# A change to a kernel

A Trainium2 kernel in Tile. Each change is traced through the code before it is run; then its result is given, and at the end why.

## The inputs

From the reference program:

~~~python
D_MODEL = 2048
BATCH = 1
SEQ = 256
DEPTH = 1
HEAD_DIM = 128
ATTN_GROUPS = ((128, 1), (512, 4), (2048, 16))
HEADS_PER_GROUP = 4
N_ATTN_HEADS = HEADS_PER_GROUP * len(ATTN_GROUPS)
ATTN_WIDTH = N_ATTN_HEADS * HEAD_DIM
ATTN_OUT_WIDTH = HEADS_PER_GROUP * HEAD_DIM
ROPE_THETA = 10000.0
POOL_WINDOWS = (2, 4, 8, 16)
POOL_GROUP_DIM = D_MODEL // 8
POOL_WIDTH = len(POOL_WINDOWS) * POOL_GROUP_DIM
N_MEM = 256
MEM_HEADS = 4
MEM_HEAD_DIM = D_MODEL // 8
MEM_WIDTH = MEM_HEADS * MEM_HEAD_DIM
N_BRANCHES = 3
IN_COLS = POOL_WIDTH + 3 * ATTN_WIDTH + MEM_WIDTH + N_BRANCHES * D_MODEL
D_FF = 5632
EPS = 1e-6
NEG = -1e30
kernel_name = "hybrid_gated_pool_dilated_mem_encoder"
_drawn_inputs = setup_inputs
def setup_inputs(seed: int = 0) -> dict:
    key = jax.random.key(seed)
    ks = iter(jax.random.split(key, 32))
    L = DEPTH
    def w(shape, fan_in):
        return jax.random.normal(next(ks), shape, jnp.float32) * fan_in ** -0.5
    def gain(shape):
        return 1.0 + 0.02 * jax.random.normal(next(ks), shape, jnp.float32)
    return {
        "x": jax.random.normal(next(ks), (BATCH, SEQ, D_MODEL), jnp.float32),
        "mem": jax.random.normal(next(ks), (BATCH, N_MEM, D_MODEL), jnp.float32),
        "positions": jnp.broadcast_to(jnp.arange(SEQ, dtype=jnp.int32), (BATCH, SEQ)),
        "ffn1_norm": gain((L, D_MODEL)),
        "ffn1_w_gate": w((L, D_MODEL, D_FF), D_MODEL),
        "ffn1_w_up": w((L, D_MODEL, D_FF), D_MODEL),
        "ffn1_w_down": w((L, D_FF, D_MODEL), D_FF),
        "mix_norm": gain((L, D_MODEL)),
        "w_in": w((L, D_MODEL, IN_COLS), D_MODEL),
        "b_gate": 0.01 * jax.random.normal(next(ks), (L, N_BRANCHES * D_MODEL), jnp.float32),
        "pool_w": w((L, len(POOL_WINDOWS), POOL_GROUP_DIM, POOL_GROUP_DIM), POOL_GROUP_DIM),
        "pool_scale": gain((L, POOL_WIDTH)),
        "mem_norm": gain((L, D_MODEL)),
        "w_mem_kv": w((L, D_MODEL, 2 * MEM_WIDTH), D_MODEL),
        "w_up_pool": w((L, POOL_WIDTH, D_MODEL), POOL_WIDTH),
        "w_up_attn": w((L, ATTN_OUT_WIDTH, D_MODEL), ATTN_OUT_WIDTH),
        "w_up_mem": w((L, MEM_WIDTH, D_MODEL), MEM_WIDTH),
        "w_out": w((L, D_MODEL, D_MODEL), D_MODEL),
        "ffn2_norm": gain((L, D_MODEL)),
        "ffn2_w_gate": w((L, D_MODEL, D_FF), D_MODEL),
        "ffn2_w_up": w((L, D_MODEL, D_FF), D_MODEL),
        "ffn2_w_down": w((L, D_FF, D_MODEL), D_FF),
        "final_norm": gain((D_MODEL,)),
    }
def setup_inputs(seed=0):
    import zlib
    import numpy as np
    out = dict(_drawn_inputs(seed))
    spreads = {}
    factors = {'ffn1_norm': 6.409,
     'mix_norm': 5.801,
     'b_gate': 35.837,
     'pool_scale': 20.088,
     'mem_norm': 35.058,
     'ffn2_norm': 25.261,
     'final_norm': 21.102}
    for name, (base, spread) in spreads.items():
        noise = np.random.default_rng([zlib.crc32(name.encode()), seed]).standard_normal(out[name].shape)
        drawn = base * np.exp(spread * noise) if base else spread * noise
        out[name] = __import__('jax').numpy.asarray(drawn.astype(out[name].dtype))
    for name, factor in factors.items():
        out[name] = (out[name] * factor).astype(out[name].dtype)
    return out
~~~

## The kernel

This version passes the check below. Parts that the changes do not touch are left out, as marked.

~~~python
from contextlib import ExitStack
import numpy as np
import concourse.bass as bass
import concourse.tile as tile
from concourse import mybir
from concourse._compat import with_exitstack
F32 = mybir.dt.float32
F32R = mybir.dt.float32r
BF16 = mybir.dt.bfloat16
I32 = mybir.dt.int32
AF = mybir.ActivationFunctionType
ALU = mybir.AluOpType
AX = mybir.AxisListType
P = 128
S = 256
T = S // P
D = 2048
KB = D // P
DFF = 5632
CW = 512
NCH = D // CW
EPS = 1e-6
NEG = -1e30
HEADS = 4
GROUPS = ((128, 1), (512, 4), (2048, 16))
WINDOWS = (2, 4, 8, 16)
POOLW = 1024
ATTNW = 1536
MEMW = 1024
C_Q = POOLW
C_K = C_Q + ATTNW
C_V = C_K + ATTNW
C_M = C_V + ATTNW
C_G = C_M + MEMW
ROUND = 1.5 * 2.0 ** 23
ROUND_FAR = 1.5 * 2.0 ** 33
WARM = 9
SPREAD = 32
SEVEN = (0, 2, 4, 6)
QUARTERS = {3: (0,), 4: (1,), 5: (2,), 6: (3,)}
STEPS = (0, 1, *sum((((c, c + 1), c + 2) for c in range(9)), ()), (9, 11))
def turn_parts():
    from fractions import Fraction
    pi = Fraction(
        314159265358979323846264338327950288419716939937510582097494459230781640628620899,
        10 ** 80,
    )
    rest = 1 / (2 * pi)
    parts = []
    for bits in (14, 26, 38, 50, 62):
        n = int(rest * 2 ** bits)
        parts.append(float(n) / 2.0 ** bits)
        rest -= Fraction(n, 2 ** bits)
    return parts
@with_exitstack
def tile_encoder_layer(ctx: ExitStack, tc: tile.TileContext, a: dict, out: bass.AP):
    nc = tc.nc
    sb = ctx.enter_context(tc.tile_pool(name="sb", bufs=1))
    ps = ctx.enter_context(tc.tile_pool(name="ps", bufs=1, space=bass.MemoryType.PSUM))
    count = [0]
    def nm(s):
        count[0] += 1
        return f"{s}{count[0]}"
    def slot(shape, dtype=F32, name="slot"):
        return sb.tile(shape, dtype, tag="slot", bufs=14, name=nm(name))
    def lslot():
        return slot([P, 2, 4, S], F32R, "lhs")
    def tmp(shape, name="tmp", dtype=F32):
        return sb.tile(shape, dtype, tag="tmp", bufs=4, name=nm(name))
    def half_tmp(shape, dtype, name):
        return sb.tile(shape, dtype, tag="half", bufs=2, name=nm(name))
    def small(shape, name="sm"):
        return sb.tile(shape, F32, tag="small", bufs=10, name=nm(name))
    def psum(i, shape, name="bank"):
        return ps.tile(shape, F32, tag=f"p{i}", bufs=1, name=nm(name))
    turn = {"acc": 0, "bank": 0}
    def acc_banks(sets=((0, 1), (2, 3))):
        turn["acc"] += 1
        return [psum(i, [P, CW], "acc") for i in sets[turn["acc"] % len(sets)]]
    def bank(shape, among=(4, 5, 6, 7)):
        turn["bank"] += 1
        return psum(among[turn["bank"] % len(among)], shape)
    def split(hi, lo, src, scale=None):
        if scale is None:
            nc.scalar.activation(hi, src, AF.Copy)
            nc.vector.tensor_sub(lo, src, hi.bitcast(F32))
        else:
            nc.scalar.activation(hi, src, AF.Copy, scale=scale)
            nc.vector.scalar_tensor_tensor(lo, src, scale, hi.bitcast(F32), op0=ALU.mult, op1=ALU.subtract)
    def operands():
        return [sb.tile([P, 2, CW], F32R, tag=tag, bufs=4, name=nm(tag)) for tag in ("wh", "wl")]
    def kept(wf, n):
        halves = [operands() for _ in range(2)]
        for i, (wh, wl) in enumerate(halves):
            m = min(2, n - 2 * i)
            split(wh[:, :m], wl[:, :m], wf[:, 2 * i : 2 * i + m])
        return halves
    def weights(w, row, col):
        wf = sb.tile([P, 4, CW], F32, tag="wf", bufs=3, name=nm("wf"))
        nc.sync.dma_start(out=wf, in_=w[col // CW, row // CW].rearrange("p (k c) -> p k c", k=4))
        return kept(wf, 4)
    def pair_weights(w, cols, j, seven, piece=2, beside=()):
        wf = sb.tile([P, 4, CW], F32, tag="wf", bufs=3, name=nm("wf"))
        beside = list(beside)
        halves = [operands() for _ in range(2)] if piece < 2 else None
        for n in range(2):
            block = w[n][cols[n] // CW, j // 2].rearrange("p (k c) -> p k c", k=4)
            for k in range(0, 2, piece):
                if beside:
                    beside.pop(0)()
                r = slice(2 * n + k, 2 * n + k + piece)
                nc.sync.dma_start(out=wf[:, r], in_=block[:, 2 * (j % 2) + k : 2 * (j % 2) + k + piece])
                if piece < 2:
                    wh, wl = halves[n]
                    split(wh[:, k : k + 1], wl[:, k : k + 1], wf[:, r])
        if not seven:
            return halves or kept(wf, 4)
        sums = slot([P, 4, CW], F32, "sums")
        nc.vector.tensor_add(sums[:, 0:2], wf[:, 1:3], wf[:, 3:4].to_broadcast([P, 2, CW]))
        nc.vector.tensor_add(sums[:, 2], sums[:, 0], wf[:, 2])
        nc.vector.tensor_add(sums[:, 3], sums[:, 2], wf[:, 0])
        th, tl = slot([P, 4, CW], F32R, "sumsh"), slot([P, 4, CW], F32R, "sumsl")
        for r in (slice(0, 2), slice(2, 4)):
            nc.scalar.activation(th[:, r], sums[:, r], AF.Copy)
            nc.vector.tensor_sub(tl[:, r], sums[:, r], th[:, r].bitcast(F32))
        return *kept(wf, 3), (th, tl)
    later = []
    pending = set()
    def queue(*work, soon=False):
        later.extend((f, soon) for f in work)
    def pop(ticks):
        due = max([k + 1 for k, (_, soon) in enumerate(later) if soon], default=0)
        n = max(-(-due // ticks), -(-len(later) // SPREAD))
        for _ in range(min(n, len(later))):
            later.pop(0)[0]()
    def flush():
        while later:
            later.pop(0)[0]()
    def gemm(lhs, w, row, col, last=False, sets=((0, 1), (2, 3))):
        parts = acc_banks(sets)
        n = 4 * len(lhs)
        order = []
        for kb in range(0, n, 4):
            order += [[(kb + k, t) for t in range(T)] for k in range(4)]
        if last:
            tail = sum(order[-6:], [])
            order = order[:-6] + [[x for x in tail if x[1] == t] for t in range(T)]
        W = {}
        for pairs in order:
            for kb, t in pairs:
                if kb // 4 not in W:
                    W[kb // 4] = weights(w, row + kb * P, col)
                L = lhs[kb // 4]
                if t == 0 and kb % 4 == 0 and id(L) in pending:
                    flush()
                if t == 0 and kb:
                    pop(n - kb)
                wh, wl = W[kb // 4][kb // 2 % 2]
                k = kb % 4
                hi = L[:, 0, k, t * P : (t + 1) * P]
                lo = L[:, 1, k, t * P : (t + 1) * P]
                nc.tensor.matmul(parts[t], lo, wh[:, k % 2], start=kb == 0, stop=False)
                nc.tensor.matmul(parts[t], hi, wh[:, k % 2], start=False, stop=False)
                nc.tensor.matmul(parts[t], hi, wl[:, k % 2], start=False, stop=kb == n - 1)
        return parts
    SEVEN_PRODUCTS = {
        "q1": (2, 1), "q7": (5, 5), "q5": (4, 4), "q6": (6, 6), "q2": (0, 0), "q4": (1, 7), "q3": (7, 2),
    }
    EIGHT_PRODUCTS = {"q2": (0, 0), "q4": (1, 0), "q3": (0, 1), "q8": (1, 1)}
    BANK = {"q1": 0, "q6": 1, "q7": 2, "q5": 3, "q2": 4, "q4": 5, "q3": 6, "q8": 7}
    def pair_gemm(lhs, w, cols, order, sevens, out, after_seven=(), before=None, pieces=None):
        pop(1)
        Q = {}
        def product(q, lhsh, lhsl, wh, wl, first, final):
            if q not in Q:
                Q[q] = psum(BANK[q], [P, CW], q)
            nc.tensor.matmul(Q[q], lhsl, wh, start=first, stop=False)
            nc.tensor.matmul(Q[q], lhsh, wh, start=False, stop=False)
            nc.tensor.matmul(Q[q], lhsh, wl, start=False, stop=final)
        def block(W, b):
            wh, wl = W[min(b // 2, 2)]
            i = b - 4 if b >= 4 else b % 2
            return wh[:, i], wl[:, i]
        def left_block(j, k, t):
            has, L = lhs[j]
            if has:
                return L[:, 0, 2 * k + t], L[:, 1, 2 * k + t]
            tile, half = L
            tok = slice(t * P, (t + 1) * P)
            return tile[:, 0, 2 * half + k, tok], tile[:, 1, 2 * half + k, tok]
        def steps(j, W):
            if j in sevens:
                L = lhs[j][1]
                for q, (i, b) in SEVEN_PRODUCTS.items():
                    yield q, (L[:, 0, i], L[:, 1, i]), block(W, b)
            else:
                for q, (t, n) in EIGHT_PRODUCTS.items():
                    for k in range(2):
                        yield q, left_block(j, k, t), block(W, 2 * n + k)
        total = {q: 0 for q in BANK}
        for j in order:
            if j in sevens:
                for q in SEVEN_PRODUCTS:
                    total[q] += 1
            else:
                for q in EIGHT_PRODUCTS:
                    total[q] += 2
        uses = {q: 0 for q in BANK}
        left = sum(7 if j in sevens else 8 for j in order)
        for j in order:
            if id(lhs[j]) in pending:
                flush()
            beside = before(j) if before is not None else ()
            W = pair_weights(w, cols, j, j in sevens, pieces(j) if pieces else 2, beside or ())
            for q, left_ops, right_ops in steps(j, W):
                uses[q] += 1
                product(q, *left_ops, *right_ops, uses[q] == 1, uses[q] == total[q])
                left -= 1
                if uses[q] == total[q]:
                    finish(q, Q, out)
                if left:
                    pop(left)
            if j == sevens[-1]:
                queue(*after_seven, soon=True)
    def finish(q, Q, out):
        (c11, c21), (c12, c22) = [[out[n][:, t] for t in range(T)] for n in range(2)]
        if q == "q1":
            nc.scalar.activation(c11, Q["q1"], AF.Copy)
        elif q == "q6":
            Q["v"] = half_tmp([P, CW], F32, "v")
            nc.vector.tensor_sub(Q["v"], Q["q6"], c11)
            nc.vector.tensor_sub(c21, Q["q7"], Q["v"])
            nc.vector.tensor_add(c12, Q["q5"], Q["v"])
            nc.vector.tensor_sub(c22, Q["q5"], c21)
        elif q not in ("q7", "q5"):
            c = {"q2": c11, "q4": c21, "q3": c12, "q8": c22}[q]
            nc.vector.tensor_add(c, Q[q], c)
    one = sb.tile([P, 1], F32, name="one")
    nc.vector.memset(one, 1.0)
    nc.scalar.activation(one, one, AF.Copy)
    idle_in = slot([P, CW], BF16, "idle")
    nc.vector.memset(idle_in, 0.0)
    idle_out = psum(7, [P, CW], "idle")
    for _ in range(WARM):
        nc.tensor.matmul(idle_out, idle_in[:, :P], idle_in, start=True, stop=True)
    gains = sb.tile([P, 4 * KB + 8], F32, name="gains")
    nc.sync.dma_start(out=gains, in_=a["gains"])
    g_ffn1, g_mix, g_mem, g_ffn2 = (gains[:, i * KB : (i + 1) * KB] for i in range(4))
    pool_scale = gains[:, 4 * KB :]
    ident = sb.tile([P, P], F32, name="ident")
    nc.gpsimd.memset(ident, 1.0)
    nc.gpsimd.affine_select(
        out=ident, in_=ident, pattern=[[-1, P]], base=0, channel_multiplier=1, compare_op=ALU.is_equal, fill=0.0
    )
    X = sb.tile([P, T, D], F32, name="X")
    def pair_tiles():
        kept, tiles = [], []
        for j in range(KB // 2):
            if j in SEVEN:
                tiles.append((True, slot([P, 2, 8, P], F32R, "seven")))
            else:
                if len(kept) % 2 == 0:
                    shared = lslot()
                kept.append(j)
                tiles.append((False, (shared, (len(kept) - 1) % 2)))
        return tiles
    def fill_pair(place, src, gain, early=False):
        seven, L = place
        if not seven:
            tile, half = L
            def part(k):
                j = 2 * half + k
                split(tile[:, 0, j], tile[:, 1, j], src()[:, k], gain[:, k : k + 1])
            return [lambda k=k: part(k) for k in range(2)]
        F = tmp([P, 8, P], "blocks")
        def own(k):
            nc.scalar.activation(
                F[:, 2 * k : 2 * k + 2], src()[:, k].rearrange("p (t c) -> p t c", t=T), AF.Copy, scale=gain[:, k : k + 1]
            )
        def sums():
            nc.vector.tensor_sub(F[:, 4], F[:, 3], F[:, 1])
            nc.vector.tensor_sub(F[:, 5], F[:, 2], F[:, 3])
            nc.vector.tensor_sub(F[:, 6], F[:, 2], F[:, 4])
            nc.vector.tensor_sub(F[:, 7], F[:, 0], F[:, 6])
        def parts(r):
            split(L[:, 0, r], L[:, 1, r], F[:, r])
        if early:
            def one(k):
                own(k)
                parts(slice(2 * k, 2 * k + 2))
            return [lambda: one(0), lambda: one(1), sums, lambda: parts(slice(4, 8))]
        return [lambda: own(0), lambda: own(1), sums, lambda: parts(slice(0, 8))]
    def turn_steps(src, half, among, then):
        state = {}
        def one(k, t):
            if not state:
                state["b"] = bank([P, 2, S], among)
            c = (2 * half + k) * P
            nc.tensor.transpose(state["b"][:, k, t * P : (t + 1) * P], src[:, t, c : c + P], ident)
        return [lambda k=k, t=t: one(k, t) for k in range(2) for t in range(T)] + then(lambda: state["b"])
    def turned_lhs(src, among, gain=None):
        L = lslot()
        pending.add(id(L))
        def then(half):
            def part(b, k=slice(0, 2)):
                r = slice(2 * half + k.start, 2 * half + k.stop)
                split(L[:, 0, r], L[:, 1, r], b()[:, k], None if gain is None else gain[:, r])
                if half and k.stop == 2:
                    pending.discard(id(L))
            if gain is None:
                return lambda b: [lambda: part(b)]
            return lambda b: [lambda k=k: part(b, slice(k, k + 1)) for k in range(2)]
        return L, [f for half in range(2) for f in turn_steps(src, half, among, then(half))]
    def turned_pairs(places, n, src, among, gain):
        pieces = []
        for half in range(2):
            place = places[2 * n + half]
            pending.add(id(place))
            g = gain[:, 2 * half : 2 * half + 2]
            pieces += turn_steps(src, half, among, lambda b, place=place, g=g: fill_pair(place, b, g))
            pieces.append(lambda place=place: pending.discard(id(place)))
        return pieces
    def turn_pieces(dst, src):
        to = dst.rearrange("p k (t i c) -> p t k i c", t=T, c=32)
        frm = src.rearrange("p t (k j c) -> p t k j c", j=4, c=32)
        def piece(i):
            for j in range(4):
                nc.vector.transpose(to[32 * j : 32 * j + 32, :, :, i], frm[32 * i : 32 * i + 32, :, :, j])
        return [lambda i=i: piece(i) for i in range(4)]
    def transposed(src, gain=None):
        L = lslot()
        pending.add(id(L))
        y = tmp([P, 4, S], "turned")
        def split_piece(half):
            r = slice(2 * half, 2 * half + 2)
            if gain is None:
                split(L[:, 0, r], L[:, 1, r], y[:, r])
            else:
                for j in range(2 * half, 2 * half + 2):
                    split(L[:, 0, j], L[:, 1, j], y[:, j], gain[:, j : j + 1])
            if half:
                pending.discard(id(L))
        queue(*turn_pieces(y, src))
        queue(*(lambda half=half: split_piece(half) for half in range(2)))
        return L
    def sumsq(ssq, t, n, src):
        junk = half_tmp([P, CW], BF16, "junk")
        nc.scalar.activation(junk, src, AF.Square, accum_out=ssq[:, t, n : n + 1])
    def rstd_tile(nt=T):
        return sb.tile([P, nt], F32, tag="rstd", bufs=4, name=nm("rstd"))
    def rstd_of(ssq, nt=T, r=None):
        if r is None:
            r = rstd_tile(nt)
        v, q = small([P, nt]), small([P, nt])
        nc.vector.reduce_sum(v, ssq, axis=AX.X)
        nc.vector.tensor_scalar(v, v, 1.0 / D, EPS, op0=ALU.mult, op1=ALU.add)
        nc.scalar.activation(q, v, AF.Sqrt)
        nc.vector.reciprocal(r, q)
        nc.vector.tensor_mul(q, r, r)
        nc.vector.tensor_mul(q, q, v)
        nc.vector.tensor_scalar(q, q, -0.5, 1.5, op0=ALU.mult, op1=ALU.add)
        nc.vector.tensor_mul(r, r, q)
        return r
    def late_rstd(ssq):
        r = rstd_tile()
        queue(lambda: rstd_of(ssq, r=r))
        return r
    def ssq_tile():
        return sb.tile([P, T, NCH], F32, tag="ssq", bufs=2, name=nm("ssq"))
    lhs1 = pair_tiles()
    ssq1 = ssq_tile()
    rstd1 = []
    xts = []
    def load_x(j):
        if j % 4 == 0:
            xts.append(slot([P, 8, S], F32, "xt"))
        xt = xts[-1][:, 2 * (j % 4) : 2 * (j % 4) + 2]
        step = 1 if j == 0 else 2
        fill = fill_pair(lhs1[j], lambda: xt, g_ffn1[:, 2 * j : 2 * j + 2], early=j == 0)
        def part(k):
            nc.sync.dma_start(out=xt[:, k : k + step], in_=a["xT"][:, 2 * j + k : 2 * j + k + step, :])
            for f in fill[:1] if step == 1 else fill:
                f()
            del fill[:1]
            if step == 1 and k == 1:
                queue(*fill)
        def rows(q):
            t, half = q // 2, slice((q % 2) * D // 2, (q % 2 + 1) * D // 2)
            nc.sync.dma_start(out=X[:, t, half], in_=a["x"][t * P : (t + 1) * P, half])
            def squares():
                for n in (2 * (q % 2), 2 * (q % 2) + 1):
                    sumsq(ssq1, t, n, X[:, t, n * CW : (n + 1) * CW])
            queue(squares)
        pieces = [lambda k=k: part(k) for k in range(0, 2, step)]
        return pieces + [lambda q=q: rows(q) for q in QUARTERS.get(j, ())]
    def ffn(lhs, rstd, w_gate, w_up, w_down, after_chunk, operand=None, first=None, side={}):
        hT = {}
        turns = []
        def up(c, after_down, before_down):
            nonlocal turns
            opening = c == 0 and first is not None
            kw = dict(before=first, pieces=lambda j: 1 if j == 0 else 2) if opening else {}
            g, u = tmp([P, T, CW], "gate"), tmp([P, T, CW], "up")
            sevens = SEVEN[-1:] if c == 0 else SEVEN[2::2] if c == 1 else SEVEN
            order = (1, 0, 3, 2, 5, 4, 6, 7) if after_down else range(KB // 2)
            pair_gemm(lhs, (w_gate, w_up), (c * CW, c * CW), order, sevens, (g, u), turns, **kw)
            if opening:
                queue(lambda: rstd.append(rstd_of(ssq1)), soon=True)
            def silu(t):
                nc.scalar.activation(g[:, t], g[:, t], AF.Silu, scale=rstd[0][:, t : t + 1])
            def product(t):
                nc.vector.scalar_tensor_tensor(
                    u[:, t], u[:, t], rstd[0][:, t : t + 1], g[:, t], op0=ALU.mult, op1=ALU.mult
                )
            queue(*(lambda t=t, f=f: f(t) for t in range(T) for f in (silu, product)), soon=True)
            hT[c], turns = turned_lhs(u, (4, 5) if before_down else (0, 1))
            if before_down:
                queue(*turns)
                turns = []
        def down(chunks, pieces, final):
            operands = [hT.pop(c) for c in range(*chunks)]
            for n in range(NCH):
                if pieces:
                    queue(*pieces[n], soon=True)
                acc = gemm(operands, w_down, chunks[0] * CW, n * CW, last=final and n == NCH - 1 and first is None)
                def residual(t, n=n, acc=acc):
                    xs = X[:, t, n * CW : (n + 1) * CW]
                    nc.vector.scalar_tensor_tensor(xs, acc[t], 0.5, xs, op0=ALU.mult, op1=ALU.add)
                    if final:
                        after_chunk(n, t)
                queue(*(lambda t=t, f=residual: f(t) for t in range(T)), soon=True)
                if final and operand is not None:
                    operand(n)
        for i, step in enumerate(STEPS):
            if isinstance(step, int):
                up(step, i > 0 and not isinstance(STEPS[i - 1], int), not isinstance(STEPS[i + 1], int))
            else:
                down(step, side.get(i, ()), i == len(STEPS) - 1)
    rope = sb.tile([P, T, 2, P], F32, name="rope")
    H = 64
    def rope_pieces():
        freq = tmp([P, H], "freq")
        pos_i = sb.tile([P, T], I32, name="pos_i")
        pos = small([P, T], "pos")
        work = slot([P, 14, T * H], F32, "angle")
        hi_r = slot([P, T * H], F32R, "hi_r")
        whole = slot([P, 10, T * H], F32, "whole")
        ang, hi, lo, acc = work[:, 10], work[:, 11], work[:, 12], work[:, 13]
        prod = work[:, :10]
        def load():
            nc.sync.dma_start(out=freq, in_=a["freq"])
            nc.sync.dma_start(out=pos_i, in_=a["positions"])
        def angles():
            nc.vector.tensor_copy(pos, pos_i)
            for t in range(T):
                nc.vector.tensor_scalar(ang[:, t * H : (t + 1) * H], freq, pos[:, t : t + 1], None, op0=ALU.mult)
            nc.vector.tensor_copy(hi_r, ang)
            nc.vector.tensor_copy(hi, hi_r.bitcast(F32))
            nc.vector.tensor_sub(lo, ang, hi)
            for i, part in enumerate(turn_parts()):
                nc.vector.tensor_scalar(work[:, i], lo, part, None, op0=ALU.mult)
                nc.vector.tensor_scalar(work[:, 5 + i], hi, part, None, op0=ALU.mult)
        def within(m):
            nc.vector.tensor_scalar(whole, prod, m, -m, op0=ALU.add, op1=ALU.add)
            nc.vector.tensor_sub(prod, prod, whole)
        def wrap(x):
            nc.vector.tensor_scalar(whole[:, 0], x, ROUND, -ROUND, op0=ALU.add, op1=ALU.add)
            nc.vector.tensor_sub(x, x, whole[:, 0])
        def total():
            nc.vector.tensor_add(acc, work[:, 4], work[:, 9])
            wrap(acc)
            for i in (3, 8, 2, 7, 1, 6, 0, 5):
                nc.vector.tensor_add(acc, acc, work[:, i])
                wrap(acc)
        def tables():
            quarter = ang
            nc.vector.tensor_scalar_add(quarter, acc, 0.25)
            wrap(quarter)
            scale = float(np.float32(2 * np.pi))
            for t in range(T):
                c, s = quarter[:, t * H : (t + 1) * H], acc[:, t * H : (t + 1) * H]
                nc.scalar.activation(rope[:, t, 0, :H], c, AF.Sin, scale=scale)
                nc.scalar.activation(rope[:, t, 0, H:], c, AF.Sin, scale=scale)
                nc.scalar.activation(rope[:, t, 1, :H], s, AF.Sin, scale=-scale)
                nc.scalar.activation(rope[:, t, 1, H:], s, AF.Sin, scale=scale)
        return [load, angles, lambda: within(ROUND_FAR), lambda: within(ROUND), total, tables]
    mem_lhs_in = []
    mem_rstd = []
    def mem_pieces():
        ssq = ssq_tile()
        rows, columns = {}, {}
        def load(t=None, n=None):
            if t is not None:
                rows[t] = slot([P, D], F32, "mem")
                nc.sync.dma_start(out=rows[t], in_=a["mem"][t * P : (t + 1) * P, :])
            else:
                columns[n] = tmp([P, 4, S], "xt")
                nc.sync.dma_start(out=columns[n], in_=a["memT"][:, 4 * n : 4 * n + 4, :])
        def squares(t, n):
            sumsq(ssq, t, n, rows[t][:, n * CW : (n + 1) * CW])
            if (t, n) == (T - 1, NCH - 1):
                mem_rstd.append(rstd_of(ssq))
        def operand(n, k):
            if k == 0:
                mem_lhs_in.append(lslot())
            L, j = mem_lhs_in[n], 4 * n + k
            split(L[:, 0, k], L[:, 1, k], columns[n][:, k], g_mem[:, j : j + 1])
        def operands(n):
            return [lambda k=k: operand(n, k) for k in range(4)]
        def all_squares(t):
            return [lambda n=n: squares(t, n) for n in range(NCH)]
        return [
            [lambda: load(n=0), lambda: load(t=0)],
            [lambda: load(n=1), lambda: load(t=1), *operands(0), *all_squares(0)],
            [lambda: load(n=2), lambda: load(n=3), *operands(1), *all_squares(1)],
            [*operands(2), *operands(3)],
        ]
    def side_work():
        return {len(STEPS) - 1: mem_pieces()}
    lhs_mix = []
    ssq2 = ssq_tile()
    def after1(n, t):
        src = X[:, :, n * CW : (n + 1) * CW]
        sumsq(ssq2, t, n, src[:, t])
    def operand1(n):
        src = X[:, :, n * CW : (n + 1) * CW]
        L, pieces = turned_lhs(src, (4, 5, 6, 7), g_mix[:, 4 * n : 4 * n + 4])
        lhs_mix.append(L)
        queue(*[lambda: None] * 2, *pieces, soon=True)
    ffn(
        lhs1, rstd1, a["ffn1_w_gate"], a["ffn1_w_up"], a["ffn1_w_down"], after1,
        operand1, first=load_x, side=side_work(),
    )
    rstd2 = late_rstd(ssq2)
    def scaled_copy(dst, acc, r):
        def copy(t):
            nc.scalar.activation(dst[:, t], acc[t], AF.Copy, scale=r[:, t : t + 1])
        queue(*(lambda t=t: copy(t) for t in range(T)), soon=True)
    def scaled_split(dst, acc, r):
        def part(t):
            split(dst[:, 0, t], dst[:, 1, t], acc[t], r[:, t : t + 1])
        queue(*(lambda t=t: part(t) for t in range(T)), soon=True)
    w_in = a["w_in"]
    mem_lhs = [lslot() for _ in range(2)]
    THREE = ((1, 0), (0, 0), (0, 1))
    def mem_head(qT, kT, v, h, L):
        state = {}
        def scores():
            b = bank([P, T, S])
            for t in range(T):
                for db in range(2):
                    j = 2 * h + db
                    for x, y in THREE:
                        nc.tensor.matmul(
                            b[:, t], qT[:, x, j, t * P : (t + 1) * P], kT[:, y, j],
                            start=db == 0 and x == 1, stop=db == 1 and y == 1,
                        )
            mx, den = small([P, T]), small([P, T])
            scale = 256 ** -0.5
            nc.vector.reduce_max(mx, b, axis=AX.X)
            nc.vector.tensor_scalar(mx, mx, -scale, None, op0=ALU.mult)
            p = half_tmp([P, T, S], F32, "pm")
            for t in range(T):
                nc.scalar.activation(
                    p[:, t], b[:, t], AF.Exp, bias=mx[:, t : t + 1], scale=scale, accum_out=den[:, t : t + 1]
                )
            nc.vector.reciprocal(den, den)
# ... lines 568 to 570 left out
        def turn(mb, t):
            if mb == t == 0:
                state["y"] = bank([P, 2, S])
            nc.tensor.transpose(
                state["y"][:, mb, t * P : (t + 1) * P], state["p"][:, t, mb * P : (mb + 1) * P], ident
            )
        def parts():
            pT = state["pT"] = tmp([P, 2, 2, S], "pTs", F32R)
            split(pT[:, 0], pT[:, 1], state["y"])
        def values(db):
            if db == 0:
                state["b"] = bank([P, 2, S])
            c = h * 2 * P + db * P
            for mb in range(2):
                for x, z in THREE:
                    nc.tensor.matmul(
                        state["b"][:, db], v[:, x, mb, c : c + P], state["pT"][:, z, mb],
                        start=mb == 0 and x == 1, stop=mb == 1 and z == 1,
                    )
        def result(L):
            j = 2 * h
            split(L[:, 0, j : j + 2], L[:, 1, j : j + 2], state["b"])
        turns = [lambda mb=mb, t=t: turn(mb, t) for t in range(T) for mb in range(2)]
        return [scores], [*turns, parts], [lambda: values(0), lambda: values(1), lambda L=L: result(L)]
    for n in range(2):
        acc = gemm(mem_lhs_in, a["w_mem_kv"], 0, n * CW)
# ... lines 597 to 599 left out
        acc = gemm(mem_lhs_in, a["w_mem_kv"], 0, MEMW + n * CW)
        v = slot([P, 2, T, CW], F32R, "vm")
        scaled_split(v, acc, mem_rstd[0])
        acc = gemm(lhs_mix, w_in, 0, C_M + n * CW)
# ... lines 604 to 610 left out
        queue(lambda n=n: pending.discard(id(mem_lhs[n])))
# ... lines 612 to 614 left out
    def convert_band(g):
        nc.scalar.activation(band[:, g : g + 2], band_f[:, g : g + 2], AF.Copy)
    queue(*(lambda g=g: convert_band(g) for g in (0, 2)))
    pool_lhs = [lslot(), lslot()]
    def pooling(n, u):
# ... lines 620 to 642 left out
        L = pool_lhs[n]
# ... lines 644 to 660 left out
        acc = gemm(lhs_mix, w_in, 0, n * CW)
        u = slot([P, 2, T, CW], F32R, "u")
        scaled_split(u, acc, rstd2)
        queue(lambda n=n, u=u: pooling(n, u))
        queue(lambda n=n: pending.discard(id(pool_lhs[n])))
    merged = [slot([P, T, 2 * CW], F32, "merged") for _ in range(2)]
    def merged_chunk(n):
        return merged[n // 2][:, :, (n % 2) * CW : (n % 2 + 1) * CW]
    def gated(i, n, lhs, w_up, first, beside=None):
        bg = half_tmp([P, CW], F32, "bg")
        nc.sync.dma_start(
            out=bg, in_=a["b_gate"][:, i * D + n * CW : i * D + (n + 1) * CW].partition_broadcast(P)
        )
        acc = gemm(lhs_mix, w_in, 0, C_G + i * D + n * CW)
        g = tmp([P, T, CW], "gate")
        def gate(t, acc=acc):
            nc.vector.scalar_tensor_tensor(
                g[:, t], acc[t], rstd2[:, t : t + 1], bg, op0=ALU.mult, op1=ALU.add
            )
            nc.scalar.activation(g[:, t], g[:, t], AF.Sigmoid)
# ... lines 681 to 685 left out
        def merge(t):
            if first:
                nc.vector.tensor_mul(m[:, t], y[t], g[:, t])
            else:
                nc.vector.tensor_mul(g[:, t], y[t], g[:, t])
                nc.vector.tensor_add(m[:, t], m[:, t], g[:, t])
# ... lines 692 to 697 left out
    def scale_rope():
        for t in range(T):
            nc.vector.tensor_scalar(rope[:, t], rope[:, t], rstd2[:, t : t + 1], None, op0=ALU.mult)
# ... lines 701 to 727 left out
        acc = gemm(lhs_mix, w_in, 0, C_V + g * CW)
# ... lines 729 to 743 left out
        scale = 128 ** -0.5
# ... lines 745 to 754 left out
    def turned_scores(state):
        def one(k, t):
            if k == t == 0:
                state["pT"] = tmp([P, 4, S], "pT")
            if k % 2 == t == 0:
                state["b"] = bank([P, 2, S])
            nc.tensor.transpose(
                state["b"][:, k % 2, t * P : (t + 1) * P], state["p"][:, t, k * P : (k + 1) * P], ident
            )
        def copy(k):
            nc.scalar.activation(state["pT"][:, k : k + 2], state["b"], AF.Copy)
        return [
            f for k in (0, 2)
            for f in [lambda i=i, t=t: one(i, t) for i in (k, k + 1) for t in range(T)] + [lambda k=k: copy(k)]
        ]
    def mix_values(h, pT):
        b = bank([P, S])
        cols = slice(h * P, (h + 1) * P)
        for mb in range(T):
            nc.tensor.matmul(b, values[0][:, mb, cols], pT[:, mb], start=mb == 0, stop=False)
        for g in (1, 2):
            for t in range(T):
                blk = slice(t * P, (t + 1) * P)
                nc.tensor.matmul(
                    b[:, blk], values[g][:, t, cols], pT[:, 1 + g, blk], start=False, stop=g == 2 and t == T - 1
                )
        split(attn_lhs[0][:, 0, h], attn_lhs[0][:, 1, h], b)
    for n in range(NCH):
        state = {}
        queue(lambda h=n, state=state: scores(h, state))
        queue(*[lambda: None] * 5, *turned_scores(state))
        gated(2, n, mem_lhs, a["w_up_mem"], False, lambda h=n, state=state: mix_values(h, state["pT"]))
    pending.add(id(attn_lhs[0]))
    queue(lambda: pending.discard(id(attn_lhs[0])))
    merged_lhs = []
    for n in range(NCH):
        gated(1, n, attn_lhs, a["w_up_attn"], False)
        merged_lhs.append(transposed(merged_chunk(n)))
    lhs3 = pair_tiles()
    ssq3 = ssq_tile()
    for n in range(NCH):
        acc = gemm(merged_lhs, a["w_out"], 0, n * CW)
        xs = X[:, :, n * CW : (n + 1) * CW]
        def residual(t, n=n, acc=acc, xs=xs):
            nc.vector.tensor_add(xs[:, t], acc[t], xs[:, t])
            sumsq(ssq3, t, n, xs[:, t])
        queue(*(lambda t=t, f=residual: f(t) for t in range(T)), soon=True)
        queue(*turned_pairs(lhs3, n, xs, (4, 5, 6, 7) if n < NCH - 1 else (0, 1), g_ffn2[:, 4 * n : 4 * n + 4]), soon=n < NCH - 1)
    rstd3 = late_rstd(ssq3)
    ssq4 = ssq_tile()
    gains4 = []
    XG = []
    def after2(n, t):
        c = slice(n * CW, (n + 1) * CW)
        if n == 0 and t == 0:
            gains4.append(slot([P, D], F32, "gf"))
            XG.extend(slot([P, D], F32, "xg") for _ in range(T))
            nc.sync.dma_start(out=gains4[0], in_=a["final_norm"].partition_broadcast(P))
        gf = gains4[0]
        sumsq(ssq4, t, n, X[:, t, c])
        nc.vector.tensor_mul(XG[t][:, c], X[:, t, c], gf[:, c])
        if n == 2 and t == T - 1:
            nc.scalar.activation(one, ssq4[:, 0, :1], AF.Sqrt)
        if n == NCH - 1:
            r = rstd_of(ssq4[:, t : t + 1], 1)
            rows = slice(t * P, (t + 1) * P)
            for c0, c1, c2 in ((0, 640, 1024), (1024, 1664, 2048)):
                nc.vector.tensor_scalar(XG[t][:, c0:c1], XG[t][:, c0:c1], r, None, op0=ALU.mult)
                nc.scalar.activation(XG[t][:, c1:c2], XG[t][:, c1:c2], AF.Copy, scale=r)
                (nc.scalar if c0 else nc.sync).dma_start(out=out[rows, c0:c2], in_=XG[t][:, c0:c2])
    ffn(lhs3, [rstd3], a["ffn2_w_gate"], a["ffn2_w_up"], a["ffn2_w_down"], after2)
    flush()
_MATRICES = [
# ... lines 828 to 830 left out
def _token_order():
    r = np.arange(16).reshape(4, 4).T.reshape(-1)
    return (r[:, None] + 16 * np.arange(S // 16)).reshape(-1)
def _constants():
# ... lines 835 to 841 left out
    for w in WINDOWS:
        lo, hi = np.clip(i - w // 2, 0, S), np.clip(i + w // 2 + 1, 0, S)
        inside = (i[:, None] >= lo) & (i[:, None] < hi)
        bands.append(inside - (hi - lo) * np.eye(S))
        counts.append(hi - lo)
    band = np.stack(bands).astype(np.float32).reshape(4, T, P, S).transpose(2, 0, 1, 3)
    inv = np.float32(1) / np.stack(counts).astype(np.float32)
# ... lines 849 to 855 left out
def kernel(**inputs):
# ... lines 857 to 859 left out
    order = _token_order()
    x = i["x"][0][order]
    def columns(v):
        return v.reshape(-1, P).T
    def blocks(v):
        return v.reshape(S, KB, P).transpose(2, 1, 0)
    def tiles(w):
        k, n = w.shape
        w = w.reshape(k // CW, 4, P, n // CW, CW).transpose(3, 0, 2, 1, 4)
        return w.reshape(n // CW, k // CW, P, 4 * CW)
# ... lines 870 to 887 left out
    args = {
        k[3:]: nc.dram_tensor(k, v.shape, mybir.dt.from_np(v.dtype), kind="ExternalInput").ap()
        for k, v in arrays.items()
    }
    out = nc.dram_tensor("out", (S, D), F32, kind="ExternalOutput").ap()
# ... lines 893 to 899 left out
~~~

## The check

Each version is built for the chip and then run in the instruction-level simulator with its race detector on. The run must end, and the outputs must be finite and agree with the reference within bounds. A version can fail by a data race, a semaphore race, a deadlock, NaN or inf, wrong values, a read of memory that it has not written, or a refusal by the build. The simulator fills memory that was never written with NaN and refuses most reads of bytes that still belong to an earlier tile. Tile gives a tile its slot at its first write; tiles of one tag take their slots in the order in which the code first writes them, while other ready work may be reordered; a deadlock over slots is found when the kernel is built. The race detector takes semaphore waits and drains, with what follows from them, as order. Queue order serves between TensorE's matmuls and transposes, except in the row-tile case below; on another engine it does not order a compute instruction's write after an earlier compute instruction's read, whatever the distance. It also counts as data races, when nothing orders them, two engines on one PSUM bank and 32-partition quadrant, reads included; two matmuls from different row tiles of one tiling mode into one bank and quadrant; and two Pool instructions in which different Q7 cores both read or both write the same 16 partitions, the cores being counted from each operand's start partition. A wait on an engine's compute instruction covers its earlier compute instructions. Most reads of SBUF or PSUM bytes last written under another tensor's name are refused, padding included.

## Change 1, to the kernel above

~~~diff
--- before.py
+++ after.py
@@ -36,9 +36,10 @@
 ROUND_FAR = 1.5 * 2.0 ** 33
 WARM = 9
 SPREAD = 32
-SEVEN = (0, 2, 4, 6)
+SEVEN = (1, 3, 4, 6, 7)
 QUARTERS = {3: (0,), 4: (1,), 5: (2,), 6: (3,)}
-STEPS = (0, 1, *sum((((c, c + 1), c + 2) for c in range(9)), ()), (9, 11))
+HID = DFF // CW
+BETWEEN = 4
 def turn_parts():
     from fractions import Fraction
     pi = Fraction(
@@ -57,6 +58,7 @@
     nc = tc.nc
     sb = ctx.enter_context(tc.tile_pool(name="sb", bufs=1))
     ps = ctx.enter_context(tc.tile_pool(name="ps", bufs=1, space=bass.MemoryType.PSUM))
+    dr = ctx.enter_context(tc.tile_pool(name="dr", bufs=1, space=bass.MemoryType.DRAM))
     count = [0]
     def nm(s):
         count[0] += 1
@@ -68,7 +70,7 @@
     def tmp(shape, name="tmp", dtype=F32):
         return sb.tile(shape, dtype, tag="tmp", bufs=4, name=nm(name))
     def half_tmp(shape, dtype, name):
-        return sb.tile(shape, dtype, tag="half", bufs=2, name=nm(name))
+        return sb.tile(shape, dtype, tag="half", bufs=3, name=nm(name))
     def small(shape, name="sm"):
         return sb.tile(shape, F32, tag="small", bufs=10, name=nm(name))
     def psum(i, shape, name="bank"):
@@ -88,7 +90,7 @@
             nc.scalar.activation(hi, src, AF.Copy, scale=scale)
             nc.vector.scalar_tensor_tensor(lo, src, scale, hi.bitcast(F32), op0=ALU.mult, op1=ALU.subtract)
     def operands():
-        return [sb.tile([P, 2, CW], F32R, tag=tag, bufs=4, name=nm(tag)) for tag in ("wh", "wl")]
+        return [sb.tile([P, 2, CW], F32R, tag=tag, bufs=6, name=nm(tag)) for tag in ("wh", "wl")]
     def kept(wf, n):
         halves = [operands() for _ in range(2)]
         for i, (wh, wl) in enumerate(halves):
@@ -168,7 +170,7 @@
     }
     EIGHT_PRODUCTS = {"q2": (0, 0), "q4": (1, 0), "q3": (0, 1), "q8": (1, 1)}
     BANK = {"q1": 0, "q6": 1, "q7": 2, "q5": 3, "q2": 4, "q4": 5, "q3": 6, "q8": 7}
-    def pair_gemm(lhs, w, cols, order, sevens, out, after_seven=(), before=None, pieces=None):
+    def pair_gemm(lhs, w, cols, order, sevens, out, after_seven=(), before=None, pieces=None, between=()):
         pop(1)
         Q = {}
         def product(q, lhsh, lhsl, wh, wl, first, final):
@@ -207,6 +209,9 @@
                     total[q] += 2
         uses = {q: 0 for q in BANK}
         left = sum(7 if j in sevens else 8 for j in order)
+        done = 0
+        between = list(between)
+        places = [BETWEEN + (7 * len(sevens) - 1 - BETWEEN) * i // max(1, len(between) - 1) for i in range(len(between))]
         for j in order:
             if id(lhs[j]) in pending:
                 flush()
@@ -218,6 +223,10 @@
                 left -= 1
                 if uses[q] == total[q]:
                     finish(q, Q, out)
+                done += 1
+                while places and done >= places[0]:
+                    places.pop(0)
+                    between.pop(0)()
                 if left:
                     pop(left)
             if j == sevens[-1]:
@@ -252,7 +261,7 @@
     nc.gpsimd.affine_select(
         out=ident, in_=ident, pattern=[[-1, P]], base=0, channel_multiplier=1, compare_op=ALU.is_equal, fill=0.0
     )
-    X = sb.tile([P, T, D], F32, name="X")
+    XD = [[dr.tile([P, CW], F32, name=f"x{n}{t}") for t in range(T)] for n in range(NCH)]
     def pair_tiles():
         kept, tiles = [], []
         for j in range(KB // 2):
@@ -371,6 +380,7 @@
     ssq1 = ssq_tile()
     rstd1 = []
     xts = []
+    rows_of = []
     def load_x(j):
         if j % 4 == 0:
             xts.append(slot([P, 8, S], F32, "xt"))
@@ -386,24 +396,35 @@
                 queue(*fill)
         def rows(q):
             t, half = q // 2, slice((q % 2) * D // 2, (q % 2 + 1) * D // 2)
-            nc.sync.dma_start(out=X[:, t, half], in_=a["x"][t * P : (t + 1) * P, half])
+            if q % 2 == 0:
+                rows_of.append(slot([P, D], F32, "x"))
+            X = rows_of[t]
+            nc.sync.dma_start(out=X[:, half], in_=a["x"][t * P : (t + 1) * P, half])
             def squares():
                 for n in (2 * (q % 2), 2 * (q % 2) + 1):
-                    sumsq(ssq1, t, n, X[:, t, n * CW : (n + 1) * CW])
+                    sumsq(ssq1, t, n, X[:, n * CW : (n + 1) * CW])
+                    nc.gpsimd.dma_start(out=XD[n][t], in_=X[:, n * CW : (n + 1) * CW])
             queue(squares)
         pieces = [lambda k=k: part(k) for k in range(0, 2, step)]
         return pieces + [lambda q=q: rows(q) for q in QUARTERS.get(j, ())]
-    def ffn(lhs, rstd, w_gate, w_up, w_down, after_chunk, operand=None, first=None, side={}):
+    def x_chunk(n):
+        xs = tmp([P, T, CW], "xs")
+        for t in range(T):
+            nc.sync.dma_start(out=xs[:, t], in_=XD[n][t])
+        return xs
+    def ffn(lhs, rstd, w_gate, w_up, w_down, after_chunk, operand=None, first=None, side=()):
         hT = {}
         turns = []
-        def up(c, after_down, before_down):
+        def up(c):
             nonlocal turns
             opening = c == 0 and first is not None
             kw = dict(before=first, pieces=lambda j: 1 if j == 0 else 2) if opening else {}
             g, u = tmp([P, T, CW], "gate"), tmp([P, T, CW], "up")
-            sevens = SEVEN[-1:] if c == 0 else SEVEN[2::2] if c == 1 else SEVEN
-            order = (1, 0, 3, 2, 5, 4, 6, 7) if after_down else range(KB // 2)
-            pair_gemm(lhs, (w_gate, w_up), (c * CW, c * CW), order, sevens, (g, u), turns, **kw)
+            sevens = SEVEN[-1:] if c == 0 else SEVEN[2:] if c == 1 else SEVEN
+            order = [j for j in range(KB // 2) if j not in sevens]
+            order = order + list(sevens) if c == 0 else list(sevens) + order
+            between = down_pieces(c - 2) if c > 1 else ()
+            pair_gemm(lhs, (w_gate, w_up), (c * CW, c * CW), order, sevens, (g, u), turns, between=between, **kw)
             if opening:
                 queue(lambda: rstd.append(rstd_of(ssq1)), soon=True)
             def silu(t):
@@ -413,29 +434,41 @@
                     u[:, t], u[:, t], rstd[0][:, t : t + 1], g[:, t], op0=ALU.mult, op1=ALU.mult
                 )
             queue(*(lambda t=t, f=f: f(t) for t in range(T) for f in (silu, product)), soon=True)
-            hT[c], turns = turned_lhs(u, (4, 5) if before_down else (0, 1))
-            if before_down:
+            hT[c], turns = turned_lhs(u, (0, 1) if c < HID - 1 else (4, 5))
+            if c == HID - 1:
                 queue(*turns)
-                turns = []
-        def down(chunks, pieces, final):
-            operands = [hT.pop(c) for c in range(*chunks)]
-            for n in range(NCH):
-                if pieces:
-                    queue(*pieces[n], soon=True)
-                acc = gemm(operands, w_down, chunks[0] * CW, n * CW, last=final and n == NCH - 1 and first is None)
-                def residual(t, n=n, acc=acc):
-                    xs = X[:, t, n * CW : (n + 1) * CW]
-                    nc.vector.scalar_tensor_tensor(xs, acc[t], 0.5, xs, op0=ALU.mult, op1=ALU.add)
-                    if final:
-                        after_chunk(n, t)
-                queue(*(lambda t=t, f=residual: f(t) for t in range(T)), soon=True)
-                if final and operand is not None:
-                    operand(n)
-        for i, step in enumerate(STEPS):
-            if isinstance(step, int):
-                up(step, i > 0 and not isinstance(STEPS[i - 1], int), not isinstance(STEPS[i + 1], int))
-            else:
-                down(step, side.get(i, ()), i == len(STEPS) - 1)
+        def down_pieces(c):
+            L = hT.pop(c)
+            W = {}
+            def piece(n, t):
+                if t == 0:
+                    W[n] = weights(w_down, c * CW, n * CW)
+                b = psum(7, [P, CW], "down")
+                for k in range(4):
+                    wh, wl = W[n][k // 2]
+                    hi = L[:, 0, k, t * P : (t + 1) * P]
+                    lo = L[:, 1, k, t * P : (t + 1) * P]
+                    nc.tensor.matmul(b, lo, wh[:, k % 2], start=k == 0, stop=False)
+                    nc.tensor.matmul(b, hi, wh[:, k % 2], start=False, stop=False)
+                    nc.tensor.matmul(b, hi, wl[:, k % 2], start=False, stop=k == 3)
+                y = half_tmp([P, CW], F32, "y")
+                nc.scalar.activation(y, b, AF.Copy, scale=0.5)
+                nc.gpsimd.dma_start(out=XD[n][t], in_=y, accum_op=ALU.add)
+            return [lambda n=n, t=t: piece(n, t) for n in range(NCH) for t in range(T)]
+        for c in range(HID):
+            up(c)
+        operands = [hT.pop(c) for c in (HID - 2, HID - 1)]
+        for n in range(NCH):
+            if side:
+                queue(*side[n], soon=True)
+            xs = x_chunk(n)
+            acc = gemm(operands, w_down, (HID - 2) * CW, n * CW, last=n == NCH - 1 and first is None)
+            def residual(t, n=n, acc=acc, xs=xs):
+                nc.vector.scalar_tensor_tensor(xs[:, t], acc[t], 0.5, xs[:, t], op0=ALU.mult, op1=ALU.add)
+                after_chunk(n, t, xs)
+            queue(*(lambda t=t, f=residual: f(t) for t in range(T)), soon=True)
+            if operand is not None:
+                operand(n, xs)
     rope = sb.tile([P, T, 2, P], F32, name="rope")
     H = 64
     def rope_pieces():
@@ -515,21 +548,18 @@
             [lambda: load(n=2), lambda: load(n=3), *operands(1), *all_squares(1)],
             [*operands(2), *operands(3)],
         ]
-    def side_work():
-        return {len(STEPS) - 1: mem_pieces()}
     lhs_mix = []
     ssq2 = ssq_tile()
-    def after1(n, t):
-        src = X[:, :, n * CW : (n + 1) * CW]
-        sumsq(ssq2, t, n, src[:, t])
-    def operand1(n):
-        src = X[:, :, n * CW : (n + 1) * CW]
+    def after1(n, t, xs):
+        nc.gpsimd.dma_start(out=XD[n][t], in_=xs[:, t])
+        sumsq(ssq2, t, n, xs[:, t])
+    def operand1(n, src):
         L, pieces = turned_lhs(src, (4, 5, 6, 7), g_mix[:, 4 * n : 4 * n + 4])
         lhs_mix.append(L)
         queue(*[lambda: None] * 2, *pieces, soon=True)
     ffn(
         lhs1, rstd1, a["ffn1_w_gate"], a["ffn1_w_up"], a["ffn1_w_down"], after1,
-        operand1, first=load_x, side=side_work(),
+        operand1, first=load_x, side=mem_pieces(),
     )
     rstd2 = late_rstd(ssq2)
     def scaled_copy(dst, acc, r):
@@ -793,10 +823,11 @@
     lhs3 = pair_tiles()
     ssq3 = ssq_tile()
     for n in range(NCH):
+        xs = x_chunk(n)
         acc = gemm(merged_lhs, a["w_out"], 0, n * CW)
-        xs = X[:, :, n * CW : (n + 1) * CW]
         def residual(t, n=n, acc=acc, xs=xs):
             nc.vector.tensor_add(xs[:, t], acc[t], xs[:, t])
+            nc.gpsimd.dma_start(out=XD[n][t], in_=xs[:, t])
             sumsq(ssq3, t, n, xs[:, t])
         queue(*(lambda t=t, f=residual: f(t) for t in range(T)), soon=True)
         queue(*turned_pairs(lhs3, n, xs, (4, 5, 6, 7) if n < NCH - 1 else (0, 1), g_ffn2[:, 4 * n : 4 * n + 4]), soon=n < NCH - 1)
@@ -804,15 +835,15 @@
     ssq4 = ssq_tile()
     gains4 = []
     XG = []
-    def after2(n, t):
+    def after2(n, t, xs):
         c = slice(n * CW, (n + 1) * CW)
         if n == 0 and t == 0:
             gains4.append(slot([P, D], F32, "gf"))
             XG.extend(slot([P, D], F32, "xg") for _ in range(T))
             nc.sync.dma_start(out=gains4[0], in_=a["final_norm"].partition_broadcast(P))
         gf = gains4[0]
-        sumsq(ssq4, t, n, X[:, t, c])
-        nc.vector.tensor_mul(XG[t][:, c], X[:, t, c], gf[:, c])
+        sumsq(ssq4, t, n, xs[:, t])
+        nc.vector.tensor_mul(XG[t][:, c], xs[:, t], gf[:, c])
         if n == 2 and t == T - 1:
             nc.scalar.activation(one, ssq4[:, 0, :1], AF.Sqrt)
         if n == NCH - 1:
~~~

### Trace

1. Hunks in the diff's order:
- `SEVEN` becomes five pairs. `STEPS` goes; `HID` is 11 and `BETWEEN` is 4.
- A DRAM pool `dr` is added.
- Tag "half" goes from 2 to 3 bufs; tags "wh" and "wl" go from 4 to 6 each.
- `pair_gemm` gains `between`, with a `places` schedule.
- Resident `X` (SBUF) is replaced by eight DRAM tiles `XD[n][t]`.
- `load_x` stages rows in slots and stores them by `nc.gpsimd.dma_start`.
- `x_chunk` reads a chunk back into a "tmp" tile.
- `up` and `down` are rewritten. `down_pieces` uses PSUM tag p7 and an accumulating DMA.
- `after1`, `operand1`, the `w_out` residual and `after2` take `xs`.

2. `SEVEN` and `pair_tiles`. Sevens 1, 3, 4, 6, 7 take five slots; pairs 0, 2, 5 are three halves, so two shared slots: seven in all (six before). Does "slot" (14) still serve? In `up(0)`: lhs1 7, xt 2, x 2, sums 3 make 14, and idle is dead. A middle `up(c)`: lhs 7, hT for c-2 and c-1 2, sums 3 make 12. The tail of ffn1: hT 2, lhs_mix 4, mem rows 2, mem lhs 4 make 12. These counts fit.

3. `early=j == 0` with pair 0 no longer a seven: `fill_pair` returns two pieces. `part(0)` runs the first and `part(1)` the second, then `queue(*fill)` queues nothing. Block k is read after its own load. Pair 0 is also not seven at c=0, since `SEVEN[-1:]` is (7,), so the `halves or kept` return still applies.

4. Order and `finish`. At c=0 the order is 0..6, then 7; at c=1 it is 4, 6, 7, then the rest; from c=2 it is 1, 3, 4, 6, 7, 0, 2, 5. In the last seven, q1 closes first and writes c11; q7 and q5 close, then q6 reads c11, Q7 and Q5. q2, q4 and q3 close later (at c=0 q2 closes after q6, in the same j), adding onto written halves. q8 belongs to non-sevens only; at c=0 it would close at j=6, before the sevens write c22. Is c22 then read unwritten? The `total` for q8 counts only non-sevens, so with 7 last, `finish("q8")` runs `tensor_add(c, Q[q], c)` before `sub(c22, ...)`. The kernel before has the same shape, though: its c=0 sevens were (6,) in order 0..7, with j=7 a non-seven after it, so q8 closed after 6. Here j=7 is the last j of all, and the case is new.

5. Following that with numbers for c=0 in ffn1: non-sevens 0..6 give `total["q8"]` = 14. `EIGHT_PRODUCTS` runs q2, q4, q3, q8, two k each; at j=6, k=1, `uses["q8"]` is 14, so `uses[q] == total[q]` holds and `finish("q8")` is traced at once. There `c` is c22 = `u[:, 1]`, and `u` is a fresh `tmp` tile that nothing has written. The add reads `u[:, 1]` before any write, and it is also the first write of `u`. Later, in j=7, `nc.vector.tensor_sub(c22, Q["q5"], c21)` overwrites c22, so q8's sum is lost too. q2, q4 and q3 have uses in j=7 (`SEVEN_PRODUCTS` contains them), so they close after the sevens began. In `SEVEN_PRODUCTS` order q1, q7, q5, q6 precede q2, q4, q3, so those three are sound. Only q8 is out of order.

6. Can an earlier line write `u` of c=0? `g, u = tmp(...), tmp(...)` are made in `up(0)`; writers are `finish`, then `silu` and `product` after `pair_gemm`. None precede q8. The order of the trace makes this add the first access, so no schedule avoids it. Bytes of a "tmp" slot used by F "blocks" tiles belong to other names; untouched ones hold NaN.

7. `between`: 8 pieces and 35 seven-steps give places 4, 8, 12, 16, 21, 25, 29, 34. All are traced before q8's first matmul (step 36 onward), so p7 passes from piece to piece and then to q8. The "wh" ring: pair j 2, W[n] 2, next pair 2 make 6, and older uses are already traced.

8. `down_pieces(c - 2)` reads hT of c-2. Its turns are queued at the last seven of `up(c-1)` with `soon=True`, and `pop(left)` at left=1 empties the due ones before `up(c)`. Banks 0 and 1 are free by then, q1 and q6 being finished.

9. `XD`: first stored in `squares` during `up(0)` and `up(1)`, accumulated from c=2, read in `x_chunk` at the tail. The accumulate is issued from GpSimd, F32 to F32; the DMA page allows accumulation only on SWDGE, and it asks for a wait between an accumulate and another access. `XD[n][t]` is a Tile tile, whose accesses are tracked for those waits. The 0.5 is applied in `activation(y, b, AF.Copy, scale=0.5)`.

10. `xs` in "tmp" (4): at the tail g10, u10, xs0 and column 0 fill it; xs2 needs a slot of that tag to come free, and xs0's transposes are popped within the next gemm. No cycle is seen.

11. Space in bytes: slot 114688, tmp 16384, half 6144, wh and wl 49152, wf 24576 make 210944. Adding gains 288, ident 512, rope 2048 gives 213792, and about 576 for the small tiles gives 214368. The Trainium skill's SBUF page gives 224 KiB less 16 KiB scratch, about 208 KiB, or 212992. Before the change the sum was 2048 less (X's 16384 exchanged for wh and wl), 212320, which fits by 672. The new sum is over by about 1376. The limit is stated as approximate, and the lines that construct the builder are left out, so a smaller scratch cannot be excluded; yet the printed figures put the new total past it.

12. Weighing. Two findings stand: the q8 add reads `u[:, 1]` unwritten in `up(0)` on every schedule, met in simulation; and the SBUF total exceeds the stated usable size, met at the build. The build comes first if the limit is the stated 212992 bytes, but that figure is approximate and part of the builder's set-up is unseen. The read in step 5 rests wholly on printed lines and needs no limit. The forecast is a read of memory never written, with a refusal for space as the rival.

Verdict before the run: it reads memory that it has not written, or goes out of bounds (chance of passing: 4 in 100).

### Result

The version was refused by the build.

~~~text
ValueError: Not enough space for pool "sb" with 209.34375 kb per partition, max_allocated=0 in MemoryType.SB. There was 207.8740234375 kb per partition left
  Pool allocated at kernel.py:59
  line 925, in kernel: tile_encoder_layer(tc, args, out)
~~~

## Trying a fix

Step 11 found it: its 214368 bytes are the message's 209.34375 kb; the 207.8740234375 kb left fall short by 1505 bytes. Returning tag "half" to 2 bufs frees 2048. Step 5's unwritten read by q8 at c=0 is mended too, by a seven before the last pair.

~~~diff
--- before.py
+++ after.py
@@ -71,5 +71,5 @@
         return sb.tile(shape, dtype, tag="tmp", bufs=4, name=nm(name))
     def half_tmp(shape, dtype, name):
-        return sb.tile(shape, dtype, tag="half", bufs=3, name=nm(name))
+        return sb.tile(shape, dtype, tag="half", bufs=2, name=nm(name))
     def small(shape, name="sm"):
         return sb.tile(shape, F32, tag="small", bufs=10, name=nm(name))
@@ -421,7 +421,7 @@
             kw = dict(before=first, pieces=lambda j: 1 if j == 0 else 2) if opening else {}
             g, u = tmp([P, T, CW], "gate"), tmp([P, T, CW], "up")
-            sevens = SEVEN[-1:] if c == 0 else SEVEN[2:] if c == 1 else SEVEN
+            sevens = SEVEN[3:4] if c == 0 else SEVEN[2:] if c == 1 else SEVEN
             order = [j for j in range(KB // 2) if j not in sevens]
-            order = order + list(sevens) if c == 0 else list(sevens) + order
+            order = range(KB // 2) if c == 0 else list(sevens) + order
             between = down_pieces(c - 2) if c > 1 else ()
             pair_gemm(lhs, (w_gate, w_up), (c * CW, c * CW), order, sevens, (g, u), turns, between=between, **kw)
~~~

The pool falls to 207.34375 kb, leaving 543 bytes. Each `y` and `v` is finished within its own piece or `finish`, so those tiles cannot form a cycle in two "half" buffers. At c=0 pair 6 now writes c22 before q8 closes in pair 7, and loads stay in order. What remains is a fault hidden by the build's refusal: the new accumulating DMAs on `XD`, the full "tmp" ring at the tail, or rounding from the fifth seven. Chance of passing: 77 in 100.

The patched version passed the check.

The run confirms that the pool now fits and that both mends pass together; the patched version was not run on a chip. The patch cures the refusal by shrinking the request. It gives up the third "half" buffer and, at c=0, takes pair 6 as the seven in place of pair 7. As no run tested the order hunk alone, the q8 fault rests on the code.

## Why change 1 failed

The deciding rule is how Tile sizes a pool: a tag holds `bufs` slots, each as large as the widest tile of that tag, and the sum must fit in what the builder has left. Before the change the "half" tag stood at two slots. The bytes that the resident `X` gave back were all spent on the deeper "wh" and "wl" tags, so only the earlier headroom of 543 bytes was left, too little for a third slot of 2048.

On a chip. The build refuses this version, so no program exists and nothing reaches a chip.

The trace in hindsight. Step 11 reached the cause, and its total was exact. Step 12 went wrong by ranking it second because the limit "is approximate". The total already exceeded the more generous 212992 bytes, and the build runs before any simulation, so the space fault had to be met first. The skill page's rounded figure is 129 bytes above the true limit, so the earlier headroom was 543 and not 672.

Step 5's fault follows from the printed lines, but no run met it: the refusal hid it, and the patched version mended it together with the space. Step 4's words "has the same shape" are loose, though the step itself goes on to give the difference. In the patched version pair 7 again comes after the seven.

Step 9's "and `up(1)`" is a small slip without effect: `pop(left)` takes at least one queued piece at each step, so the `squares` queued at pairs 3 to 6 are traced within `up(0)`.

To carry over. When a change alters `bufs`, tile sizes or resident SBUF tiles, add each tag's change in bytes against the headroom of the version that fitted. For a sum past even the approximate limit of the skill page, forecast a refusal by the build, which comes before any fault that only a run can meet.
